# A change to a kernel

A Trainium2 kernel in Tile for eight cores. Each change is traced through the code before it is run; then its result is given, and at the end why.

## The inputs

From the reference program:

~~~python
D_MODEL = 1024
BATCH = 1
SEQ = 256
DEPTH = 2
HG_HEADS = 4
HG_DK = 128
HG_DV = 128
HG_WIDTH = HG_HEADS * HG_DV
HG_CHUNK = 64
DA_HEADS = 4
DA_HEAD_DIM = 64
DA_V_DIM = 2 * DA_HEAD_DIM
DA_WIDTH = DA_HEADS * DA_V_DIM
Q_BLOCK = 128
D_FF = 2816
N_EXPERTS = 8
TOP_K = 2
D_FF_EXPERT = 3584
N_DENSE = (DEPTH + 1) // 2
N_MOE = DEPTH // 2
ADA_CHUNKS = 6
EPS = 1e-6
IN_SIZES = (HG_HEADS * HG_DK, HG_HEADS * HG_DK, HG_WIDTH, HG_WIDTH,
            DA_HEADS * 2 * DA_HEAD_DIM, DA_HEADS * 2 * DA_HEAD_DIM, DA_WIDTH,
            D_MODEL, D_MODEL)
D_IN = sum(IN_SIZES)
kernel_name = "hybrid_hgrn2_diffattn_moe_adaln"
_drawn_inputs = setup_float32
def setup_float32(seed: int = 0) -> dict:
    key = jax.random.key(0)
    ks = jax.random.split(key, 24)
    f32 = jnp.float32
    D = D_MODEL
    def nrm(k, shape, scale):
        return jax.random.normal(k, shape, f32) * scale
    def gain(k, shape):
        return 1.0 + 0.05 * jax.random.normal(k, shape, f32)
    return {
        "x": nrm(ks[0], (BATCH, SEQ, D), 1.0),
        "c": nrm(ks[1], (BATCH, D), 1.0),
        "ada_w": nrm(ks[2], (DEPTH, D, ADA_CHUNKS * D), 0.5 * D ** -0.5),
        "ada_b": nrm(ks[3], (DEPTH, ADA_CHUNKS * D), 0.02),
        "norm_mix_g": gain(ks[4], (DEPTH, D)),
        "norm_ffn_g": gain(ks[5], (DEPTH, D)),
        "w_in": nrm(ks[6], (DEPTH, D, D_IN), D ** -0.5),
        "hgrn_lb_logits": nrm(ks[7], (DEPTH, HG_HEADS * HG_DK), 0.5),
        "hgrn_norm_g": gain(ks[8], (DEPTH, HG_DV)),
        "da_qnorm_g": gain(ks[9], (DEPTH, DA_HEAD_DIM)),
        "da_knorm_g": gain(ks[10], (DEPTH, DA_HEAD_DIM)),
        "da_lambda": nrm(ks[11], (DEPTH, 4, DA_HEAD_DIM), 0.1),
        "da_subln_g": gain(ks[12], (DEPTH, DA_V_DIM)),
        "w_branch_a": nrm(ks[13], (DEPTH, HG_WIDTH, D), HG_WIDTH ** -0.5),
        "w_branch_b": nrm(ks[14], (DEPTH, DA_WIDTH, D), DA_WIDTH ** -0.5),
        "w_out": nrm(ks[15], (DEPTH, D, D), D ** -0.5),
        "ffn_w1": nrm(ks[16], (N_DENSE, D, D_FF), D ** -0.5),
        "ffn_w3": nrm(ks[17], (N_DENSE, D, D_FF), D ** -0.5),
        "ffn_w2": nrm(ks[18], (N_DENSE, D_FF, D), D_FF ** -0.5),
        "moe_router": nrm(ks[19], (N_MOE, D, N_EXPERTS), D ** -0.5),
        "moe_w1": nrm(ks[20], (N_MOE, N_EXPERTS, D, D_FF_EXPERT), D ** -0.5),
        "moe_w3": nrm(ks[21], (N_MOE, N_EXPERTS, D, D_FF_EXPERT), D ** -0.5),
        "moe_w2": nrm(ks[22], (N_MOE, N_EXPERTS, D_FF_EXPERT, D), D_FF_EXPERT ** -0.5),
    }
def setup_float32(seed=0):
    import zlib
    import numpy as np
    out = dict(_drawn_inputs(seed))
    spreads = {}
    factors = {'hgrn_norm_g': 4.492,
     'da_qnorm_g': 5.262,
     'da_knorm_g': 4.406,
     'da_lambda': 2.669,
     'da_subln_g': 4.607}
    for name, (base, spread) in spreads.items():
        noise = np.random.default_rng([zlib.crc32(name.encode()), seed]).standard_normal(out[name].shape)
        drawn = base * np.exp(spread * noise) if base else spread * noise
        out[name] = __import__('jax').numpy.asarray(drawn.astype(out[name].dtype))
    for name, factor in factors.items():
        out[name] = (out[name] * factor).astype(out[name].dtype)
    return out
def setup_inputs():
    return {k: jnp.asarray(v).astype(jnp.bfloat16) for k, v in setup_float32(0).items()}
~~~

## The kernel

This version passes the check below. Parts that the changes do not touch are left out, as marked.

~~~python
import math
import numpy as np
import ml_dtypes
import concourse.bass as bass
from concourse import mybir
G8 = [list(range(8))]
BF = mybir.dt.bfloat16
FH = mybir.dt.float16
F32 = mybir.dt.float32
I32 = mybir.dt.int32
A = mybir.ActivationFunctionType
O = mybir.AluOpType
# ... lines 13 to 61 left out
def kernel(tc, ins, outs):
    nc = tc.nc
    V, S, P, T = nc.vector, nc.scalar, nc.gpsimd, nc.tensor
    out = outs[0]
    pid = nc.partition_id()
# ... lines 67 to 69 left out
    with tc.sbuf_pool(name="cst", bufs=1) as cst, \
# ... lines 71 to 73 left out
        def psum(dt=F32):
            return pp.tile([128, 512 if dt == F32 else 1024], dt, name="psb", tag="psb")
        def after(inst, marker):
            if marker is not None:
                tc.add_manual_dep(inst.ins, marker.ins.name, mybir.DependencyInfo(mybir.DependencyClass.Sync, mybir.DependencyReason.DATA),
                                  reason="weight stream pacing")
        acts, pend = [], []
        def order_only(inst, prev):
            tc.add_manual_dep(inst.ins, prev.ins.name, mybir.DependencyInfo(mybir.DependencyClass.NoSync, mybir.DependencyReason.SCHED_ONLY),
                              reason="activation table order")
        def act(*a, **kw):
            inst = S.activation(*a, **kw)
            for p in pend:
                order_only(inst, p)
            acts.append(inst)
            if len(acts) > 3:
                pend.clear()
            return inst
# ... lines 92 to 107 left out
        def kp(ap):
            return ap.rearrange("(k p) c -> p k c", p=128)
# ... lines 110 to 112 left out
        def piece(key, off, n, c, src, parts=128):
            pieces.append((key, off, n, c, src, parts))
        def add_ada(l):
            src = kp(ins["ada_w"][l])
            for h in range(2):
                piece(f"ada{l}{h}", 0, 4, 768, src[:, 4 * h:4 * h + 4])
        def add_win(l):
            src = kp(ins["w_in"][l])
            base = (pid % 4) * 128 + (pid // 4) * 2048
            for j in (1, 0, 2, 3):
                piece(f"wA{l}", 1024 * j, 8, 128, src[:, :, bass.ds(base + 512 * j, 128)])
            for j in range(2):
                piece(f"wB{l}", 1024 * j, 8, 128, src[:, :, bass.ds(pid * 128 + 3584 + 1024 * j, 128)])
        def add_out(l):
# ... lines 127 to 132 stand in the diff
        piece("f1", 0, 8, 352, kp(ins["ffn_w1"][0]))
        piece("f3", 0, 8, 352, kp(ins["ffn_w3"][0]))
# ... lines 135 to 146 stand in the diff
                piece(f"d{c}", 2048 * h, 2, 1024, kp(ins["moe_w2"][0, 0, r0:r0 + 256]))
        ptr = [0]
        def stream(n, marker=None):
            for _ in range(n):
                if ptr[0] >= len(pieces):
                    return
                key, off, k, c, src, parts = pieces[ptr[0]]
                if key not in ring_tiles and len(order) >= RING and order[len(order) - RING] not in consumed:
                    return
                ptr[0] += 1
                dst = view(key, k, c, off)
                if parts < 128:
                    dst = dst[0:parts]
                after(nc.sync.dma_start(out=dst, in_=src), marker)
# ... lines 161 to 166 left out
        nc.sync.dma_start(out=crow[:], in_=ins["c"][0].rearrange("(k p) -> k p", p=128))
        nc.scalar.dma_start(out=cB[:], in_=tb_b[:, :])
        stream(1)
        R_AB, R_NM, R_NF, R_HG, R_SL, R_LB, R_QN, R_KN, R_LV = 8, 20, 36, 52, 54, 56, 58, 60, 62
        nc.scalar.dma_start(out=rows[8:20, :], in_=ins["ada_b"].rearrange("l (j p) -> (l j) p", p=128))
        nc.scalar.dma_start(out=rows[20:36, :], in_=ins["norm_mix_g"].rearrange("l (j p) -> (l j) p", p=128))
        nc.scalar.dma_start(out=rows[36:52, :], in_=ins["norm_ffn_g"].rearrange("l (j p) -> (l j) p", p=128))
        stream(1)
        xes = tc.sbuf_pool(name="entry", bufs=1)
        xe = xes.__enter__()
        xt = xe.tile([128, 2, 1024], BF, name="xt")
# ... lines 178 to 197 stand in the diff
        iota1 = cB[:, 384:512]
        maskt = cB[:, 512:704].rearrange("p (l t) -> p l t", t=32)
# ... lines 200 to 202 left out
        ones = onest[:]
# ... lines 204 to 207 left out
        idh = cst.tile([128, 128], FH, name="idh")
        V.tensor_copy(idh[:], ident)
        cF = cst.tile([128, 128], F32, name="cF")
        P.tensor_copy(cF[:], ident)
        vec = cst.tile([128, 128], F32, name="vec")
        ps = psum(dt=BF)
        T.transpose(ps[:, 0:8], crow[:], ident[0:8, 0:8])
        tmp = cst.tile([128, 4, 8], F32, name="cst_tmp")
        V.tensor_copy(tmp[:, 3], ps[:, 0:8])
        act(tmp[:, 0], tmp[:, 3], A.Exp, scale=-1.0)
        V.tensor_scalar(tmp[:, 1], tmp[:, 0], 1e18, 1.0, O.min, O.add)
        V.reciprocal(tmp[:, 2], tmp[:, 1])
        cs = cst.tile([128, 8], FH, name="cs")
        V.tensor_tensor(cs[:], tmp[:, 3], tmp[:, 2], O.mult)
        ps = psum(dt=BF)
        T.transpose(ps[:, 0:128], rows[:], ident)
        V.tensor_copy(vec[:, 8:52], ps[:, 8:52])
        onehot = cst.tile([128, 8], F32, name="onehot")
        V.tensor_copy(onehot[:], cP[:, 0:8])
        agt = {}
        for n, sh, dt in (("ada0", [128, 8, 6], F32), ("ada1", [128, 8, 6], F32), ("o", [128, 8, 256], FH), ("y", [128, 8, 256], FH),
                          ("x", [128, 8, 154], F32), ("f", [128, 8, 256], BF)):
            agt[n] = wk.tile(sh, dt, name="ag_" + n)
        agv = {n: agt[n][:] for n in ("ada0", "ada1", "o", "y", "f")}
        agv["x"] = agt["x"][:, :, 0:130]
        agv["r"] = agt["x"][:]
        agv["m"] = agt["f"][:].rearrange("p r (t c) -> p r t c", t=2)
        agv["z"] = agt["o"][:].bitcast(BF).rearrange("p r f -> p (r f)").rearrange("p (t d) -> p t d", t=2)
        nsem = 13
        with tc.collective(replica_groups=G8, shared_outs=[t[:] for t in agt.values()], sems=nsem) as cc:
            sem_i = [0]
            def gather(name, src, repeat="R p f -> S p R f", rearrange=None, sizes=None):
                sem = cc.sems[sem_i[0]]
                sem_i[0] += 1
                dst = agv[name]
                if rearrange:
                    inc = cc.remote_dma_broadcast_einops(dst, src, remote_sem=sem, rearrange=rearrange)
                else:
# ... lines 246 to 252 stand in the diff
                        for k in range(4):
                            T.matmul(ps[:, 6 * h + j:6 * h + j + 1], view(f"ada{l}{h}", 4, 768)[:, k, 128 * j:128 * j + 128],
                                     cs[:, 4 * h + k:4 * h + k + 1], start=k == 0, stop=k == 3)
                done(f"ada{l}0", f"ada{l}1")
                mine = wk.tile([128, 6], F32, name="ada_m", tag=f"ada_m{l}")
                adb = wk.tile([128, 6], F32, name="ada_b", tag=f"ada_b{l}")
# ... lines 259 to 264 stand in the diff
                V.scalar_tensor_tensor(res[:, 1], fv[:, 4], 1.0, vec[:, R_NF + 8 * l:R_NF + 8 * l + 8], O.add, O.mult)
                shb = cst.tile([128, 2, 8], FH, name=f"shb{l}")
                V.tensor_copy(shb[:], fv[:, 0:4:3])
                own_t = cst.tile([128, 5, 8], F32, name=f"ownt{l}")
                oh = onehot[:].unsqueeze(1).broadcast_to([128, 2, 8])
                V.tensor_tensor(own_t[:, 0:2], res[:], oh, O.mult)
                V.tensor_tensor(own_t[:, 2:4], fv[:, 2:6:3], oh, O.mult)
                V.tensor_tensor(own_t[:, 4], fv[:, 3], onehot[:], O.mult)
# ... lines 273 to 279 stand in the diff
            for t in range(2):
                act(xsq[:], xt[:, t], A.Square, accum_out=st[:, t:t + 1])
            act(st[:, 2:4], st[:, 0:2], A.Ln, scale=1.0 / 1024, bias=epst[:])
            act(st[:, 2:4], st[:, 2:4], A.Exp, scale=-0.5)
# ... lines 284 to 305 stand in the diff
            lvv = vec[:, R_LV:R_LV + 8].rearrange("p (l b) -> p l b", b=2)
            lamp = cst.tile([128, 4], F32, name="lamp")
# ... lines 308 to 312 left out
            for i in range(2):
                T.matmul(ps[:, 0:4], ones, lampb[:, i], start=i == 0, stop=i == 1)
            lams = cst.tile([128, 4], F32, name="lams")
            act(lams[:], ps[:, 0:4], A.Exp)
            nlam = cst.tile([128, 2], F32, name="nlam")
            lam_init = [0.8 - 0.6 * math.exp(-0.3 * l) for l in range(2)]
            gq = cst.tile([128, 2], F32, name="gq")
            gsl = cst.tile([128, 2], F32, name="gsl")
            V.tensor_scalar(gq[:], vec[:, R_QN:R_QN + 2], 0.125, None, O.mult)
            for l in range(2):
                V.tensor_tensor(nlam[:, l:l + 1], lams[:, 2 * l + 1:2 * l + 2], lams[:, 2 * l:2 * l + 1], O.subtract)
                V.tensor_scalar(nlam[:, l:l + 1], nlam[:, l:l + 1], -lam_init[l], None, O.add)
                V.tensor_scalar(gsl[:, l:l + 1], vec[:, R_SL + l:R_SL + l + 1], 1.0 - lam_init[l], None, O.mult)
            lb = cst.tile([128, 4], F32, name="lb")
            V.tensor_tensor(lb[:, 0:1], vec[:, R_LB:R_LB + 1], vec[:, R_LB + 1:R_LB + 2], O.subtract)
            act(lb[:, 1:2], lb[:, 0:1], A.Exp)
            V.tensor_scalar(lb[:, 1:2], lb[:, 1:2], 1.0, None, O.add)
            V.reciprocal(lb[:, 2:3], lb[:, 1:2])
            V.tensor_scalar(lb[:, 3:4], lb[:, 2:3], -1.0, 1.0, O.mult, O.add)
            lnp = cst.tile([128, 1], F32, name="lnp")
            act(lnp[:], lb[:, 3:4], A.Ln)
            def rstd_from(dst, src, n):
                act(dst, src, A.Ln, scale=1.0 / n, bias=epst[:])
                return act(dst, dst, A.Exp, scale=-0.5)
            def bcast_rstd(full, tag):
                tot = wk.tile([128, 2], F32, name="tot", tag="tot" + tag)
                V.tensor_reduce(tot[:], full[:, :, 128:130].rearrange("p r t -> p t r"), X, O.add)
                rstd_from(tot[:], tot[:], 1024)
                rep = wk.tile([128, 2, 128], FH, name="rep", tag="rep")
                V.tensor_copy(rep[:], tot[:].unsqueeze(2).broadcast_to([128, 2, 128]))
                ps = psum()
                for t in range(2):
                    T.matmul(ps[:, 128 * t:128 * t + 128], rep[:, t], idh[:], start=True, stop=True)
                R = wk.tile([128, 256], F32, name="R", tag="R")
                act(R[:], ps[:, 0:256], A.Copy)
                return R
            def send_x(a_own):
                pay = wk.tile([128, 130], F32, name="pay", tag="pay")
                V.tensor_scalar(pay[:].bitcast(FH)[:, 0:256], xr[:], a_own, None, O.mult)
                sq = wk.tile([128, 256], BF, name="sqx", tag="sqx")
                act(sq[:], xr[:], A.Square)
                ps = psum()
                for t in range(2):
# ... lines 356 to 366 stand in the diff
            def mixer(l, hsrc, R, bias_sh):
# ... lines 368 to 375 stand in the diff
                if R is not None:
                    psb = psum()
                    for j in range(6):
                        for k in range(8):
# ... lines 380 to 385 stand in the diff
                    first = None
                    for k in range(8):
# ... lines 388 to 390 left out
                def block_ev(j, ps):
                    if R is None:
                        act(dst[j], ps[:, 0:256], A.Copy)
                    else:
                        t = wk.tile([128, 256], F32, name="evt", tag=f"evt{j % 2}")
                        V.tensor_tensor(t[:], ps[:, 0:256], R[:], O.mult)
                        act(dst[j], t[:], A.Identity, bias=bias[:, j:j + 1])
                mk = None
                for j in (1, 0, 2, 3):
                    ps, m = block_mm(j)
# ... lines 401 to 429 stand in the diff
                V.tensor_tensor(ya[:, 0], psA[:, 0:256], sg[:, 0], O.mult)
# ... lines 431 to 456 stand in the diff
                V.scalar_tensor_tensor(na, z, -1.0, z, O.mult, O.min)
                act(e, na, A.Exp)
                act(ln, e, A.Ln, bias=1.0)
# ... lines 460 to 463 left out
                act(f[:], ls, A.Exp)
                if l == 0:
                    V.tensor_tensor_scan(b2[:, 1], onesf[:], ls, 0.0, O.mult, O.add)
                    V.tensor_tensor(kd[:], ls, z, O.subtract)
                    act(qk[:, 0], kd[:], A.Exp)
                else:
                    V.tensor_tensor(kd[:], ls, z, O.subtract)
                    V.tensor_scalar(f[:], f[:], lb[:, 3:4], lb[:, 2:3], O.mult, O.add)
                    V.tensor_scalar(f[:], f[:], 1e-18, None, O.max)
                    act(ls, f[:], A.Ln)
                    act(qk[:, 0], kd[:], A.Exp, bias=lnp[:])
                    V.tensor_tensor_scan(b2[:, 1], onesf[:], ls, 0.0, O.mult, O.add)
                V.tensor_scalar(b2[:, 0], b2[:, 1], -1.0, None, O.mult)
                D = wk.tile([128, 7, 256], F32, name="hgD")
                F = wk.tile([128, 7, 256], FH, name="hgF")
                Wl = wk.tile([128, 8, 256], FH, name="hgW")
                def halves(tile, h, mid):
                    n = 128 // h
                    if mid:
                        return bass.AP(tile[:].tensor, h - 1, [[512, 128], [2 * h, n], [256, 2], [0, h]])
                    return bass.AP(tile[:].tensor, 0, [[512, 128], [2 * h, n], [256 + h, 2], [1, h]])
                def lv(t, i, h):
                    return t[:, i].rearrange("p (n a b) -> p n a b", a=2, b=h)
                hs = [B // 2 for B in LV]
                for i in range(7):
# ... lines 489 to 506 stand in the diff
                    o0 = 128 * t
                    T.matmul(psS[0:64, 128 + 64 * t:192 + 64 * t], Wl[:, 1, o0:o0 + 64], Wl[:, 1, o0 + 64:o0 + 128], start=True, stop=True)
                for t in range(2):
                    for hh in range(2):
                        o0 = 128 * t + 64 * hh
                        T.matmul(psS[64 * hh:64 * hh + 32, 256 + 32 * t:288 + 32 * t], Wl[:, 2, o0:o0 + 32], Wl[:, 2, o0 + 32:o0 + 64], start=True, stop=True)
                Sv = STt[:].rearrange("p (a c) -> p a c", a=3)[:, 0:3:2]
                act(Sv[0:64, :, 64:128], psS[0:64, 128:256].rearrange("p (a c) -> p a c", a=2), A.Copy)
# ... lines 515 to 521 stand in the diff
                        pr = slice(32 * (j % 4), 32 * (j % 4) + 32)
                        cr = slice(32 * j, 32 * j + 32)
                        if i == 5:
                            lh, rh = qk[:, 0, cr], qk[:, 1, cr]
                        elif i == 4:
                            lh, rh = qk[:, 0, cr], Wl[:, 7, cr]
# ... lines 528 to 532 left out
                Gr = wk.tile([128, 2, 32], FH, name="hgGr")
                with nc.allow_low_precision(reason="the masks are disjoint: one term of each sum is not zero"):
                    V.tensor_reduce(Gr[:], Gm[:].rearrange("p l t c -> p t c l"), X, O.add)
                Sd = wk.tile([128, 2, 128], FH, name="hgSd")
# ... lines 537 to 545 stand in the diff
                    T.matmul(pso[:, 128 * t:128 * t + 128], vt[:, t], Sd[:, t], start=False, stop=t == 1)
                sq = wk.tile([128, 256], BF, name="hsqh")
                act(sq[:], pso[:, 0:256], A.Square)
                og = wk.tile([128, 256], F32, name="og_h")
                V.scalar_tensor_tensor(og[:], pso[:, 0:256], vec[:, R_HG + l:R_HG + l + 1], gs[:], O.mult, O.mult)
                ps = psS
                T.matmul(ps[:, 0:256], ones, sq[:], start=True, stop=True)
# ... lines 553 to 564 stand in the diff
                V.tensor_copy(vt[:], psv[:, 0:256].rearrange("p (t c) -> p t c", t=2))
                sc = wk.tile([128, 2, 384], F32, name="sc")
                mx = wk.tile([128, 4], F32, name="mx")
                lsum = wk.tile([128, 4], F32, name="lsum")
# ... lines 569 to 575 stand in the diff
                    for i in range(2):
                        cr = slice(128 * i, 128 + 256 * i)
                        V.tensor_reduce(mx[:, 2 * c + i:2 * c + i + 1], sc[:, c, cr], X, O.max, negate=True)
                        act(pe[:, c, cr], sc[:, c, cr], A.Exp, bias=mx[:, 2 * c + i:2 * c + i + 1],
# ... lines 580 to 583 left out
                w = wk.tile([128, 384], FH, name="wda")
                for i in range(2):
# ... lines 586 to 596 stand in the diff
                sq = wk.tile([128, 256], BF, name="hsqo")
                act(sq[:], pso[:, 0:256], A.Square)
                ps = psq
                T.matmul(ps[:, 0:256], ones, sq[:], start=True, stop=True)
                og = wk.tile([128, 256], F32, name="og_d")
                V.tensor_scalar(og[:], pso[:, 0:256], gsl[:, l:l + 1], None, O.mult)
                rs = wk.tile([128, 256], F32, name="hrso")
# ... lines 604 to 617 stand in the diff
                return view(("f1", "f3")[i], 8, 352)
            psb = psum()
            for i in range(2):
                for j in range(3):
                    for k in range(8):
                        T.matmul(psb[0:cw[j], 3 * i + j:3 * i + j + 1], fw(i)[:, k, 128 * j:128 * j + cw[j]], AD0["shb"][:, 1, k:k + 1],
# ... lines 624 to 628 left out
            with tc.sbuf_pool(name="ffp", bufs=1, reuse_waits="tile") as wf:
                table(SET_SILU)
                hid = wf.tile([128, 3, 256], BF, name="hid")
                mk = None
                for j in range(3):
                    c = cw[j]
                    tt = wf.tile([128, 2, 256], F32, name="ftt", tag=f"ftt{j}")
                    for i in range(2):
                        ps = psum()
                        for k in range(8):
                            m = T.matmul(ps[0:c, 0:256], fw(i)[:, k, 128 * j:128 * j + c], xa[:, k, 0:256], start=k == 0, stop=k == 7)
                            mk = mk or m
                        V.tensor_tensor(tt[0:c, i], ps[0:c, 0:256], Rf[0:c], O.mult)
                    act(tt[0:c, 0], tt[0:c, 0], A.Silu, bias=fb[0:c, j:j + 1])
# ... lines 643 to 649 stand in the diff
                    ps = psum()
# ... lines 651 to 654 left out
                        V.tensor_copy(fo[:, d], ps[:, 0:256])
# ... lines 656 to 680 stand in the diff
            sq = wk.tile([128, 256], BF, name="sqx", tag="sqx")
            act(sq[:], xr[:], A.Square)
            shr = wk.tile([128, 128], FH, name="shr")
            V.tensor_copy(shr[:], AD1["own"][:, 4:5].broadcast_to([128, 128]))
            pst = psum(dt=FH)
            for t in range(2):
                T.transpose(pst[:, 128 * t:128 * t + 128], xa2[:, 128 * t:128 * t + 128], idh[:])
            psl = psum()
            T.matmul(psl[:, 18:26], shr[:], rt[:], start=True, stop=True)
            for t in range(2):
                T.matmul(psl[:, 9 * t:9 * t + 8], xa2[:, 128 * t:128 * t + 128], rt[:], start=True, stop=True)
                T.matmul(psl[:, 9 * t + 8:9 * t + 9], sq[:, 128 * t:128 * t + 128], ones[:, 0:1], start=True, stop=True)
# ... lines 693 to 698 stand in the diff
                V.tensor_reduce(red[:], rf[:, :, 128:154].rearrange("p r c -> p c r"), X, O.add)
# ... lines 700 to 703 left out
                for t in range(2):
                    V.scalar_tensor_tensor(lg[:, t], rv[:, t, 0:8], rstd[:, t:t + 1], red[:, 18:26], O.mult, O.add)
# ... lines 706 to 711 left out
                V.tensor_reduce(rr[:, :, 0], owl[:], X, O.add)
# ... lines 713 to 717 left out
                T.matmul(psp[:, 1:2], ones, msk[:, 0:1], start=False, stop=True)
                T.matmul(psp[:, 2:3], ones, msk[:, 0:1], start=True, stop=False)
                T.matmul(psp[:, 2:3], ones, msk[:, 1:2], start=False, stop=True)
                pm = wm.tile([128, 4], F32, name="pm")
                V.scalar_tensor_tensor(pm[:, 0:2], psp[:, 0:2], 1.0, msk[:], O.add, O.mult)
                V.tensor_scalar(pm[:, 2:4], pm[:, 0:2], -128.0, None, O.add)
                cnt = wm.tile([128, 1], I32, name="cnt")
                V.tensor_copy(cnt[:], psp[:, 2:3])
                Psel = wm.tile([128, 2, 128], FH, name="Psel")
                for t in range(2):
                    V.tensor_scalar(Psel[:, t], iota1, pm[:, t:t + 1], rstd[:, t:t + 1], O.is_equal, O.mult)
                V.tensor_tensor(rr[:, :, 0], rr[:, :, 0], m8[:, :, 0], O.subtract)
                V.tensor_tensor(rr[:, :, 2], m8[:, :, 1], m8[:, :, 0], O.subtract)
                act(rr[:, :, 0:3:2], rr[:, :, 0:3:2], A.Exp)
                V.tensor_scalar(rr[:, :, 2], rr[:, :, 2], 1.0, None, O.add)
# ... lines 733 to 735 left out
                hE = wm.tile([128, 8, 128], FH, name="hE")
                def select(dst, P_):
                    mk = None
                    for h in range(2):
                        ps = psum()
                        for k in range(4):
                            for t in range(2):
                                m = T.matmul(ps[:, 128 * k:128 * k + 128], rx[:, 4 * h + k, 128 * t:128 * t + 128], P_[:, t], start=t == 0, stop=t == 1)
                                mk = mk or m
# ... lines 745 to 752 stand in the diff
                        V.tensor_scalar(Pc[:, t], iota1, pm[:, off + t:off + t + 1], rr[:, t, 3:4], O.is_equal, O.mult)
                    psc = psum(dt=BF)
                    for t in range(2):
                        T.transpose(psc[:, 128 * t:128 * t + 128], Pc[:, t], ident)
# ... lines 757 to 761 left out
                for c in range(7):
                    wg, wu = view(f"g{c}", 8, 512), view(f"u{c}", 8, 512)
                    pg, pu = psum(), psum()
                    for (p_, w_) in ((pg, wg), (pu, wu)):
                        for j in range(4):
                            for k in range(8):
                                T.matmul(p_[:, 128 * j:128 * j + 128], w_[:, k, 128 * j:128 * j + 128], hE[:, k], start=k == 0, stop=k == 7)
# ... lines 769 to 772 left out
                    stream(200)
# ... lines 774 to 776 left out
                with tc.If(nrt > 128):
                    overflow(tc, nc, ins, wm, psum, pm, rstd, rr, iota1, select, ptrans, yov)
# ... lines 779 to 817 left out
    V, S, T = nc.vector, nc.scalar, nc.tensor
# ... lines 819 to 851 left out
~~~

## The check

Each version is built for the chip and then run in the instruction-level simulator with its race detector on. The run must end, and the outputs must be finite and agree with the reference within bounds. A version can fail by a data race, a semaphore race, a deadlock, NaN or inf, wrong values, a read of memory that it has not written, or a refusal by the build. The simulator fills memory that was never written with NaN and refuses most reads of bytes that still belong to an earlier tile. Tile gives a tile its slot at its first write; tiles of one tag take their slots in the order in which the code first writes them, while other ready work may be reordered; a deadlock over slots is found when the kernel is built.

## Change 1, to the kernel above

~~~diff
--- before.py
+++ after.py
@@ -127,6 +127,10 @@
             piece(f"wB{l}", 2048, 4, 128, kp(ins["w_branch_a"][l]))
             piece(f"wB{l}", 2560, 4, 128, kp(ins["w_branch_b"][l]))
             piece(f"wB{l}", 3072, 8, 128, ins["w_out"][l].rearrange("(p k) c -> p k c", k=8))
+        def add_gu(c):
+            for nm, w in (("g", "moe_w1"), ("u", "moe_w3")):
+                for h in range(2):
+                    piece(f"{nm}{c}", 2048 * h, 4, 512, kp(ins[w][0, 0])[:, 4 * h:4 * h + 4, 512 * c:512 * c + 512])
         add_ada(0)
         add_win(0)
         add_out(0)
@@ -135,12 +139,12 @@
         piece("f2", 0, 2, 1024, kp(ins["ffn_w2"][0, 0:256]))
         piece("f2", 2048, 1, 1024, ins["ffn_w2"][0, 256:352].unsqueeze(1), 96)
         add_ada(1)
+        add_gu(0)
+        add_gu(1)
         add_win(1)
         add_out(1)
-        for c in range(7):
-            for nm, w in (("g", "moe_w1"), ("u", "moe_w3")):
-                for h in range(2):
-                    piece(f"{nm}{c}", 2048 * h, 4, 512, kp(ins[w][0, 0])[:, 4 * h:4 * h + 4, 512 * c:512 * c + 512])
+        for c in range(2, 7):
+            add_gu(c)
         for c in range(7):
             for h in range(2):
                 r0 = 512 * c + 256 * h
@@ -178,20 +182,18 @@
         nc.sync.dma_start(out=xt[:], in_=ins["x"][0].rearrange("(t p) d -> p t d", p=128))
         xo = xe.tile([128, 2, 128], BF, name="xo")
         nc.scalar.dma_start(out=cP[:], in_=tb_p[bass.ds(pid, 1)].rearrange("o p c -> (o p) c"))
-        stream(4)
         rows2 = cst.tile([128, 128], BF, name="rows2")
         P.memset(rows2[:], 0.0)
-        nc.scalar.dma_start(out=rows2[52:54, :], in_=ins["hgrn_norm_g"][:, :])
-        nc.scalar.dma_start(out=rows2[54:56, :], in_=ins["da_subln_g"][:, :])
-        nc.scalar.dma_start(out=rows2[56:58, :], in_=ins["hgrn_lb_logits"][:, :])
+        nc.gpsimd.dma_start(out=rows2[52:54, :], in_=ins["hgrn_norm_g"][:, :])
+        nc.gpsimd.dma_start(out=rows2[54:56, :], in_=ins["da_subln_g"][:, :])
+        nc.gpsimd.dma_start(out=rows2[56:58, :], in_=ins["hgrn_lb_logits"][:, :])
         for R_, nm in ((R_QN, "da_qnorm_g"), (R_KN, "da_knorm_g")):
-            nc.scalar.dma_start(out=rows2[R_:R_ + 2, :].rearrange("l (h d) -> l h d", h=2),
+            nc.gpsimd.dma_start(out=rows2[R_:R_ + 2, :].rearrange("l (h d) -> l h d", h=2),
                                 in_=ins[nm][:, :].unsqueeze(1).broadcast_to([2, 2, 64]))
-        nc.scalar.dma_start(out=rows2[62:70, 0:64], in_=ins["da_lambda"].rearrange("l a d -> (l a) d"))
+        nc.gpsimd.dma_start(out=rows2[62:70, 0:64], in_=ins["da_lambda"].rearrange("l a d -> (l a) d"))
         rt = cst.tile([128, 8], BF, name="rt")
-        nc.scalar.dma_start(out=rt[:], in_=ins["moe_router"][0])
-        stream(2)
-        nc.sync.dma_start(out=xo[:], in_=ins["x"][0].rearrange("(t p) d -> p t d", p=128)[:, :, bass.ds(pid * 128, 128)])
+        nc.gpsimd.dma_start(out=rt[:], in_=ins["moe_router"][0])
+        stream(1)
         ident = cB[:, 0:128]
         bones = cB[:, 128:256]
         triu = cB[:, 256:384]
@@ -246,7 +248,7 @@
                     inc = cc.remote_dma_broadcast_einops(dst, src, remote_sem=sem, repeat=repeat, sizes=sizes)
                 cc.wait_inc(sem, inc, acquire=[dst])
                 return dst
-            def ada_layer(l):
+            def ada_layer(l, hook=None):
                 ps = psum()
                 for h in range(2):
                     for j in range(6):
@@ -259,6 +261,7 @@
                 V.tensor_tensor(adb[:], ps[:, 0:6], vec[:, R_AB + 6 * l:R_AB + 6 * l + 6], O.add)
                 V.tensor_tensor(mine[:], ps[:, 6:12], adb[:], O.add)
                 full = gather(f"ada{l}", mine[:])
+                hook and hook(cc.last_trigger)
                 fv = full.rearrange("p r j -> p (r j)").rearrange("p (c k) -> p c k", k=8)
                 res = cst.tile([128, 2, 8], F32, name=f"adaA{l}")
                 V.scalar_tensor_tensor(res[:, 0], fv[:, 1], 1.0, vec[:, R_NM + 8 * l:R_NM + 8 * l + 8], O.add, O.mult)
@@ -273,7 +276,11 @@
                 own = cst.tile([128, 5], F32, name=f"own{l}")
                 V.tensor_reduce(own[:], own_t[:], X, O.add)
                 return dict(fv=fv, a=res, shb=shb, own=own)
-            AD0 = ada_layer(0)
+            def start_rest(trig):
+                stream(3, trig)
+                after(nc.sync.dma_start(out=xo[:], in_=ins["x"][0].rearrange("(t p) d -> p t d", p=128)[:, :, bass.ds(pid * 128, 128)]), trig)
+                stream(17, trig)
+            AD0 = ada_layer(0, start_rest)
             AD = {0: AD0}
             xsq = xe.tile([128, 1024], BF, name="xsq")
             st = xe.tile([128, 4], F32, name="st")
@@ -284,22 +291,22 @@
             xn = xe.tile([128, 2, 1024], FH, name="xn")
             for t in range(2):
                 V.tensor_scalar(xn[:, t], xt[:, t], st[:, 2 + t:3 + t], None, O.mult)
-            xr = wk.tile([128, 256], F32, name="xr")
+            hT = xe.tile([128, 8, 256], FH, name="hT")
+            pts = [psum(dt=FH) for _ in range(2)]
+            for k in range(8):
+                for t in range(2):
+                    T.transpose(pts[k // 4][:, 256 * (k % 4) + 128 * t:256 * (k % 4) + 128 * t + 128], xn[:, t, 128 * k:128 * k + 128], idh[:])
             ps = psum(dt=BF)
             for t in range(2):
                 T.transpose(ps[:, 128 * t:128 * t + 128], xo[:, t], ident)
+            for k in (0, 4, 1, 5, 2, 6, 3, 7):
+                pv = pts[k // 4][:, 256 * (k % 4):256 * (k % 4) + 256]
+                if k >= 4:
+                    act(hT[:, k], pv, A.Identity, scale=AD0["a"][:, 0, k:k + 1], bias=AD0["fv"][:, 0, k:k + 1])
+                else:
+                    V.tensor_scalar(hT[:, k], pv, AD0["a"][:, 0, k:k + 1], AD0["fv"][:, 0, k:k + 1], O.mult, O.add)
+            xr = wk.tile([128, 256], F32, name="xr")
             V.tensor_copy(xr[:], ps[:, 0:256])
-            hT = xe.tile([128, 8, 256], FH, name="hT")
-            for k in range(8):
-                if k % 4 == 0:
-                    ps = psum(dt=FH)
-                pv = ps[:].rearrange("p (k t) -> p k t", k=4)
-                for t in range(2):
-                    T.transpose(pv[:, k % 4, 128 * t:128 * t + 128], xn[:, t, 128 * k:128 * k + 128], idh[:])
-                if k % 2:
-                    act(hT[:, k], pv[:, k % 4], A.Identity, scale=AD0["a"][:, 0, k:k + 1], bias=AD0["fv"][:, 0, k:k + 1])
-                else:
-                    V.tensor_scalar(hT[:, k], pv[:, k % 4], AD0["a"][:, 0, k:k + 1], AD0["fv"][:, 0, k:k + 1], O.mult, O.add)
             ps = psum(dt=BF)
             T.transpose(ps[:, 0:128], rows2[:], ident)
             V.tensor_copy(vec[:, 52:128], ps[:, 52:128])
@@ -356,11 +363,8 @@
                     T.matmul(ps[:, t:t + 1], sq[:, 128 * t:128 * t + 128], ones[:, 0:1], start=True, stop=True)
                 V.tensor_copy(pay[:, 128:130], ps[:, 0:2])
                 return gather("x", pay[:])
-            def sigmoid(dst, x, bias=None):
-                if bias is None:
-                    act(dst, x, A.Exp, scale=-1.0)
-                else:
-                    act(dst, x, A.Exp, scale=-1.0, bias=bias)
+            def sigmoid(dst, x, prev):
+                order_only(act(dst, x, A.Exp, scale=-1.0), prev)
                 V.tensor_scalar(dst, dst, 1e18, 1.0, O.min, O.add)
                 act(dst, dst, A.Ln)
                 act(dst, dst, A.Exp, scale=-1.0)
@@ -368,8 +372,7 @@
                 pj = wk.tile([128, 2, 256], F32, name="pj", tag="pj")
                 qk = wk.tile([128, 2, 256], FH, name="qk", tag="qk")
                 vb = wk.tile([128, 256], FH, name="vb", tag="vb")
-                gt = wk.tile([128, 2, 256], F32, name="gt", tag="gt")
-                dst = [qk[:, 1], pj[:, 0], vb[:], pj[:, 1], gt[:, 0], gt[:, 1]]
+                dst = [qk[:, 1], pj[:, 0], vb[:], pj[:, 1]]
                 bias = None
                 def wcol(j):
                     return view(f"wA{l}", 8, 128, 1024 * j) if j < 4 else view(f"wB{l}", 8, 128, 1024 * (j - 4))
@@ -380,6 +383,8 @@
                             T.matmul(psb[:, j:j + 1], wcol(j)[:, k], bias_sh[:, k:k + 1], start=k == 0, stop=k == 7)
                     bias = wk.tile([128, 6], F32, name="pbias")
                     V.tensor_copy(bias[:], psb[:, 0:6])
+                    nbias = wk.tile([128, 6], F32, name="pnbias")
+                    V.tensor_scalar(nbias[:], bias[:], -1.0, None, O.mult)
                     R = R()
                 def block_mm(j):
                     ps = psum()
@@ -401,29 +406,40 @@
                     block_ev(j, ps)
                     mk = mk or m
                 done(f"wA{l}")
+                pa = [psum(), psum(), psum()]
+                for p_ in pa:
+                    T.matmul(p_[:, 0:1], ident, ones[:, 0:1], start=True, stop=True)
                 ps4 = block_mm(4)[0]
                 ps5 = block_mm(5)[0]
                 op = wk.tile([128, 256], FH, name="op", tag="op")
-                yield mk
                 with tc.If(pid < 4) as cmp:
                     with tc.sbuf_pool(name=f"hgp{l}", bufs=1, reuse_waits="tile") as ph:
-                        hg_body(l, pj, qk, vb, op, ph)
+                        hg_body(l, pj, qk, vb, op, pa, ph)
                 with cmp.Else():
                     with tc.sbuf_pool(name=f"dap{l}", bufs=1, reuse_waits="tile") as ph:
-                        da_body(l, pj, qk, vb, op, ph)
+                        da_body(l, pj, qk, vb, op, pa, ph)
                 oall = gather("o", op[:])
-                block_ev(4, ps4)
-                block_ev(5, ps5)
+                trig = cc.last_trigger
+                yield trig
                 sg = wk.tile([128, 2, 256], F32, name="sg", tag="sg")
-                sigmoid(sg[:], gt[:])
+                for i, p_ in enumerate((ps4, ps5)):
+                    if R is None:
+                        m = act(sg[:, i], p_[:, 0:256], A.Exp, scale=-1.0)
+                    else:
+                        m = V.tensor_tensor(sg[:, i], p_[:, 0:256], R[:], O.mult)
+                        act(sg[:, i], sg[:, i], A.Exp, scale=-1.0, bias=nbias[:, 4 + i:5 + i])
+                    after(m, trig)
+                V.tensor_scalar(sg[:], sg[:], 1e18, 1.0, O.min, O.add)
+                act(sg[:], sg[:], A.Ln)
+                act(sg[:], sg[:], A.Exp, scale=-1.0)
                 wpa = view(f"wB{l}", 8, 128, 2048)
                 wo = view(f"wB{l}", 8, 128, 3072)
-                psA = psum()
+                psA = pa[0]
                 mk = None
                 for k in range(4):
                     m = T.matmul(psA[:, 0:256], wpa[:, k], oall[:, k], start=k == 0, stop=k == 3)
                     mk = mk or m
-                psB = psum()
+                psB = pa[1]
                 for k in range(4, 8):
                     T.matmul(psB[:, 0:256], wpa[:, k], oall[:, k], start=k == 4, stop=k == 7)
                 ya = wk.tile([128, 2, 256], F32, name="ya", tag="ya")
@@ -431,26 +447,25 @@
                 V.tensor_tensor(ya[:, 1], psB[:, 0:256], sg[:, 1], O.mult)
                 yb = wk.tile([128, 256], FH, name="yb", tag="yb")
                 V.tensor_tensor(yb[:], ya[:, 0], ya[:, 1], O.add)
-                yield mk
                 yall = gather("y", yb[:], repeat="R (a b) f -> S (R a) b f", sizes={"b": 8})
-                ps = psum()
+                yield cc.last_trigger
+                ps = pa[2]
                 mk = None
                 for k in range(8):
                     m = T.matmul(ps[:, 0:256], wo[:, k], yall[:, k], start=k == 0, stop=k == 7)
                     mk = mk or m
                 done(f"wB{l}")
                 V.scalar_tensor_tensor(xr[:], ps[:, 0:256], AD[l]["own"][:, 2:3], xr[:], O.mult, O.add)
-                yield mk
-            def head_norm(wk, o, n, lhsT, gain, dst, tag):
+                yield None
+            def head_norm(wk, o, n, lhsT, gain, dst, ps, tag):
                 sq = wk.tile([128, 256], BF, name="hsq", tag="hsq" + tag)
                 act(sq[:], o, A.Square)
-                ps = psum()
                 T.matmul(ps[:, 0:256], lhsT, sq[:], start=True, stop=True)
                 rs = wk.tile([128, 256], F32, name="hrs", tag="hrs" + tag)
                 rstd_from(rs[:], ps[:, 0:256], n)
                 V.scalar_tensor_tensor(dst, o, gain, rs[:], O.mult, O.mult)
                 return ps
-            def hg_body(l, pj, qk, vb, op, wk):
+            def hg_body(l, pj, qk, vb, op, pa, wk):
                 z, g = pj[:, 0], pj[:, 1]
                 a = wk.tile([128, 4, 256], F32, name="hga")
                 na, e, ln, ls = a[:, 0], a[:, 1], a[:, 2], a[:, 3]
@@ -489,18 +504,18 @@
                     (P if i >= 5 else V).tensor_tensor(lv(D, i, hs[i]), halves(b2, hs[i], False), halves(b2, hs[i], True), O.subtract)
                     if i in (0, 2, 4, 6):
                         i0 = max(i - 1, 0)
-                        act(F[:, i0:i + 1], D[:, i0:i + 1], A.Exp)
+                        lastF = act(F[:, i0:i + 1], D[:, i0:i + 1], A.Exp)
                         for m in range(i0, i + 1):
                             V.tensor_tensor(lv(Wl, m, hs[m]), lv(F, m, hs[m]), halves(qk, hs[m], False), O.mult)
                 P.tensor_tensor(Wl[:, 7], f[:], qk[:, 1], O.mult)
                 STt = wk.tile([128, 384], FH, name="hgST")
                 P.memset(STt[:], 0.0)
-                psv = psum(dt=FH)
+                psv = pa[2][:].bitcast(FH)[:, 512:1024]
                 for t in range(2):
                     T.transpose(psv[:, 128 * t:128 * t + 128], vb[:, 128 * t:128 * t + 128], idh[:])
                 vt = wk.tile([128, 2, 128], FH, name="vt_h")
                 V.tensor_copy(vt[:], psv[:, 0:256].rearrange("p (t c) -> p t c", t=2))
-                psS = psum()
+                psS = pa[0]
                 T.matmul(psS[:, 0:128], Wl[:, 0, 0:128], Wl[:, 0, 128:256], start=True, stop=True)
                 act(STt[:, 128:256], psS[:, 0:128], A.Copy)
                 for t in range(2):
@@ -515,7 +530,7 @@
                 for hh in range(2):
                     act(Sv[64 * hh:64 * hh + 32, :, 64 * hh + 32:64 * hh + 64],
                         psS[64 * hh:64 * hh + 32, 256:320].rearrange("p (a c) -> p a c", a=2), A.Copy)
-                psG = psum()
+                psG = pa[1]
                 Gv = psG[:, 0:384].rearrange("p (l t c) -> p l t c", l=6, t=2)
                 for i in (5, 0, 1, 2, 3, 4):
                     for j in range(8):
@@ -537,9 +552,9 @@
                 V.tensor_tensor(Sd[:].rearrange("p t (j c) -> p t j c", c=32), Gr[:].unsqueeze(2).broadcast_to([128, 2, 4, 32]),
                                 cB[:, 704:708].unsqueeze(1).unsqueeze(3).broadcast_to([128, 2, 4, 32]), O.mult)
                 gs = wk.tile([128, 256], F32, name="gs_h")
-                sigmoid(gs[:], g)
+                sigmoid(gs[:], g, lastF)
                 P.tensor_tensor(gs[:], gs[:], g, O.mult)
-                pso = psum()
+                pso = pa[2]
                 T.matmul(pso[:, 0:256], vt[:, 0], STt[:, 0:256], start=True, stop=False)
                 T.matmul(pso[:, 128:256], vt[:, 1], STt[:, 256:384], start=False, stop=False)
                 for t in range(2):
@@ -553,12 +568,12 @@
                 rs = wk.tile([128, 256], F32, name="hrsh")
                 rstd_from(rs[:], ps[:, 0:256], 128)
                 V.tensor_tensor(op[:], og[:], rs[:], O.mult)
-            def da_body(l, pj, qk, vb, op, wk):
+            def da_body(l, pj, qk, vb, op, pa, wk):
                 qn = wk.tile([128, 256], FH, name="qn")
                 kn = wk.tile([128, 256], FH, name="kn")
-                psk = head_norm(wk, pj[:, 0], 64, bones, vec[:, R_KN + l:R_KN + l + 1], kn[:], "k")
-                psq = head_norm(wk, qk[:, 1], 64, bones, gq[:, l:l + 1], qn[:], "q")
-                psv = psum(dt=FH)
+                psk = head_norm(wk, pj[:, 0], 64, bones, vec[:, R_KN + l:R_KN + l + 1], kn[:], pa[0], "k")
+                psq = head_norm(wk, qk[:, 1], 64, bones, gq[:, l:l + 1], qn[:], pa[1], "q")
+                psv = pa[2][:].bitcast(FH)
                 for t in range(2):
                     T.transpose(psv[:, 128 * t:128 * t + 128], vb[:, 128 * t:128 * t + 128], idh[:])
                 vt = wk.tile([128, 2, 128], FH, name="vt_d")
@@ -569,7 +584,7 @@
                 pe = wk.tile([128, 2, 384], F32, name="pexp")
                 for c in range(2):
                     pr = slice(64 * c, 64 * c + 64)
-                    ps = psum()
+                    ps = (psk, psq)[c]
                     T.matmul(ps[:, 0:128], qn[pr, 0:128], kn[pr, 0:128], start=True, stop=True)
                     T.matmul(ps[:, 128:384], qn[pr, 128:256], kn[pr, :], start=True, stop=True)
                     V.tensor_tensor(sc[:, c], ps[:, 0:384], abias, O.add)
@@ -586,11 +601,11 @@
                     cr = slice(128 * i, 128 + 256 * i)
                     V.tensor_scalar(pe[:, 1, cr], pe[:, 1, cr], rl[:, 2 + i:3 + i], None, O.mult)
                     V.scalar_tensor_tensor(w[:, cr], pe[:, 0, cr], rl[:, i:i + 1], pe[:, 1, cr], O.mult, O.add)
-                psw = psum(dt=FH)
+                psw = psv[:, 512:896]
                 for i in range(3):
                     T.transpose(psw[:, 128 * i:128 * i + 128], w[:, 128 * i:128 * i + 128], idh[:])
                 wT = wk.tile([128, 384], FH, name="wT")
-                V.tensor_copy(wT[:], psw[:, 0:384])
+                V.tensor_copy(wT[:], psw)
                 pso = psk
                 T.matmul(pso[:, 0:256], vt[:, 0], wT[:, 0:256], start=True, stop=False)
                 T.matmul(pso[:, 128:256], vt[:, 1], wT[:, 256:384], start=False, stop=True)
@@ -604,14 +619,13 @@
                 rstd_from(rs[:], ps[:, 0:256], 128)
                 V.tensor_tensor(op[:], og[:], rs[:], O.mult)
             mx0 = mixer(0, hT, None, None)
-            mk = next(mx0)
-            stream(9, mk)
-            mk = next(mx0)
+            stream(2, next(mx0))
+            stream(2, next(mx0))
+            AD[1] = AD1 = ada_layer(1)
+            next(mx0)
             xes.__exit__(None, None, None)
-            stream(1, mk)
-            mk = next(mx0)
-            stream(1, mk)
             xa32 = send_x(AD0["own"][:, 1:2])
+            stream(6, cc.last_trigger)
             xa = agt["x"][:].bitcast(FH)
             cw = [128, 128, 96]
             def fw(i):
@@ -643,7 +657,6 @@
                     V.scalar_tensor_tensor(hid[0:c, j], tt[0:c, 1], fb[0:c, 3 + j:4 + j], tt[0:c, 0], O.add, O.mult)
                 table(SET_LN)
                 done("f1", "f3")
-                stream(5, mk)
                 fo = wf.tile([128, 8, 256], BF, name="fo")
                 f2 = view("f2", 3, 1024)
                 for d in range(8):
@@ -656,25 +669,20 @@
                     else:
                         act(fo[:, d], ps[:, 0:256], A.Copy)
                 done("f2")
-                AD1 = ada_layer(1)
-                AD[1] = AD1
                 fr = gather("f", fo[:], rearrange="R p S f -> S p R f")
+                stream(4, cc.last_trigger)
             ps = psum()
             mk = None
             for r in range(8):
                 m = T.matmul(ps[:, 0:256], ident, fr[:, r], start=r == 0, stop=r == 7)
                 mk = mk or m
             V.scalar_tensor_tensor(xr[:], ps[:, 0:256], AD0["own"][:, 3:4], xr[:], O.mult, O.add)
-            stream(4, mk)
             xa32 = send_x(AD1["own"][:, 0:1])
-            xa = agt["x"][:].bitcast(FH)
+            stream(15, cc.last_trigger)
             mx1 = mixer(1, xa, lambda: bcast_rstd(xa32, "m"), AD1["shb"][:, 0])
-            mk = next(mx1)
-            stream(9, mk)
-            mk = next(mx1)
-            stream(1, mk)
-            mk = next(mx1)
-            stream(1, mk)
+            stream(2, next(mx1))
+            stream(2, next(mx1))
+            next(mx1)
             pay = wk.tile([128, 154], F32, name="payr")
             xa2 = wk.tile([128, 256], FH, name="xa2")
             V.tensor_scalar(xa2[:], xr[:], AD1["own"][:, 1:2], None, O.mult)
@@ -693,6 +701,7 @@
             act(pay[:].bitcast(FH)[:, 0:256], pst[:, 0:256], A.Copy)
             V.tensor_copy(pay[:, 128:154], psl[:, 0:26])
             rf = gather("r", pay[:])
+            stream(200, cc.last_trigger)
             rx = rf.bitcast(FH)
             with tc.sbuf_pool(name="moe", bufs=1, reuse_waits="tile") as wm:
                 red = wm.tile([128, 26], F32, name="red")
@@ -745,8 +754,7 @@
                         V.tensor_tensor(dst[:, 4 * h:4 * h + 4], ps[:].rearrange("p (k c) -> p k c", k=4),
                                         AD1["fv"][:, 3, 4 * h:4 * h + 4].unsqueeze(2).broadcast_to([128, 4, 128]), O.add)
                     return mk
-                mk = select(hE, Psel)
-                stream(200, mk)
+                select(hE, Psel)
                 def ptrans(off):
                     Pc = wm.tile([128, 2, 128], BF, name="Pc", tag="Pc")
                     for t in range(2):
~~~

### Trace

1. The diff in order.
   - `add_gu` is added, and g0, u0, g1, u1 move before `add_win(1)` in `pieces`.
   - `rows2` and `rt` loads move to gpsimd; the `xo` load moves into a hook.
   - `ada_layer` gains `hook`; `start_rest` issues 3 pieces, `xo`, then 17 pieces, all after the ada0 trigger.
   - The entry transposes use two PSUM tiles `pts`, and `hT` is evacuated by ACT for k≥4 and Vector for k<4.
   - `sigmoid` takes `prev`; `gt` goes and `nbias` comes.
   - Three PSUM tiles `pa` are written before the If and serve both bodies and the three later products.
   - `sg` is computed from `ps4`, `ps5` after the "o" trigger; yields return triggers.
   - `ada_layer(1)` moves between "y" and the y product; stream counts change.

2. Piece table. ada0 has 2 pieces, wA0 4 (total 6), wB0 2+3 (11), f1 12, f3 13, f2 15, ada1 17, g0 19, u0 21, g1 23, u1 25, wA1 29, wB1 34. Does each consumer come after its last piece?
   - Two `stream(1)` calls give ada0, and the third gives one wA0 piece.
   - `stream(3, trig)` reaches 6, so wA0 is whole; `stream(17, trig)` reaches at most 23, so wB0, f1, f3, f2 and ada1 are covered if the ring admits them.

3. RING is on a left-out line, so the ring test is run for several sizes. Key indices: ada00 0, ada01 1, wA0 2, wB0 3, f1 4, f3 5, f2 6, ada10 7, ada11 8, g0 9, u0 10, g1 11, u1 12, wA1 13, wB1 14.
   - RING 10: at `start_rest`, keys 0 and 1 are consumed, so g1 (needs key 1) enters and the total is 23. After the first yield wA0 is done: u1 enters, 25. After the second, wA1 needs wB0, which is not done: still 25. `stream(6)` follows `done(wB0)`: wA1 enters, 29, and wB1 needs f1, so it stops. `stream(4)` gives 33. `stream(15)` gives the fifth wB1 piece and then g2, u2, g3, u3, stopping where key 19 needs g0. Total 42, before `mixer(1)` reads wA1 or wB1.
   - RING 8: totals 19, 21, 21, 23, 27, then 42, and layer 1 is again whole.
   - RING 11: 23, 25, 27, 33, 37, then onward, also whole.

4. Can the early g0..u1 tiles trap the ring? Every new key k demands that key k−RING is consumed, and the keys enter in order, so at most RING tiles are unconsumed when a key's first write is traced. g0 is read only in the MoE loop, but by then wA1 and wB1 are loaded. The MoE loop's `stream(200)` resumes as chunks end. No cycle follows.

5. Do the triggers on the sync queue form a cycle? The ada0 trigger needs `mine`, which needs only ada00 and ada01, issued earlier without a marker, plus `crow`, `cB` and `rows`. The "o" trigger needs wA0, whose first piece has no marker and whose other three are issued behind ada0's trigger only. The f weights, likewise, do not wait on f's trigger. Each marker precedes its DMA in code, and the payload of each marker needs only earlier pieces. Closed. `cc.last_trigger` comes from the builder and its definition is not printed; its use matches `marker.ins.name`.

6. `xo` is written under `start_rest`, which `AD0 = ada_layer(0, start_rest)` runs; its transposes are traced later. `xe` is still open. `rows2` is memset on gpsimd and then loaded by plain bf16 copies, whose overlap with the memset is a tracked write-after-write. gpsimd DMA of a plain broadcast source is legal. `vec[:, 52:128]` still reads after the transpose of `rows2`.

7. Entry transposes: k=0 goes to `pts[0]` 0..255, k=3 to 768..1023, k=4 to `pts[1]` 0..255, k=7 to 768..1023. Each bank holds 1024 FH columns, 2048 bytes, so all fit. Evacuation reads the same slices, with ACT only on `pts[1]` and Vector only on `pts[0]`; the two engines meet in no bank.

8. PSUM slots: `pa` takes three, `ps4`, `ps5` two, and the ada1 tile one: six live. The Trainium skill's PSUM page gives 8 banks per partition; the bufs count is left out. The old hg body held psv, psS, psG, pso, ps4, ps5 together, also six, so the new demand matches what was already fitted. In the bodies no `psum()` call remains, so nothing there waits for a slot. The one-column matmuls give `pa` its slots outside the If; that column is not read before being rewritten with start=True.

9. hg on `pa[2]`: `psv` covers FH columns 512..1023, bytes 1024..2047, and `pso` covers F32 columns 0..255, bytes 0..1023. Could a transpose land inside the `pso` accumulation and clear its bits, as the skill's PSUM page says of a 2-byte transpose? The first `pso` matmul reads `vt`, which is copied from both transposes; they complete earlier. `pa[0]` and `pa[1]` replace psS and psG with the same columns.

10. da: `psk` is `pa[0]`, `psq` is `pa[1]`. Scores overwrite `psk[:, 0:384]` only after `rstd_from` has read it, a tracked write-after-read that also follows from kn. `psw = psv[:, 512:896]` is 384 columns, equal to `wT`. `pso = psk` starts after `sc[:, 0]` has been read, since wT descends from it. `ps = psq` likewise.

11. Gates. Layer 0: exp(−x) read directly from PSUM, min 1e18, add 1, Ln, Exp(−·): sigmoid. Layer 1: ps·R, then exp(−(ps·R) + nbias) with nbias = −bias, columns 4 and 5: the same value. `nbias` exists whenever `R` does. `dst` has four entries and `block_ev` runs only for j in 0..3. `order_only(..., lastF)` links two ACT instructions in one branch, backward in code, so no cycle.

12. Remote buffers: does moving ada1 expose an overwrite? "ada1" has its own tile. The second "x" payload depends on `fr` from every core, and each core's `fo` depends on its `xa` reads. Layer 1's "o" comes after "x" gathers that follow every core's `oall` reads. Each gather takes its own `cc.sems` entry, and all cores trace the same order.

13. Lifetimes: `hT` is last read in `block_mm(5)`, before `xes.__exit__`. `AD1` is set before `send_x(AD1[...])` and the mixer's `AD[l]`. The dropped second `xa` is the same view. `gt` frees 2048 bytes against 24 for `pnbias`.

14. Forecast: no fault is found on the printed lines. The riskiest new access is the shared bank `pa[2]` of transposes and accumulation; `V.tensor_copy(vt[:], ...)` orders it. Left-out lines for RING and the trigger attribute leave some doubt. A pass is expected.

Verdict before the run: it passes the check (chance of passing: 80 in 100).

### Result

The version passed the check.

## Why change 1 passed

A near version deadlocked:

~~~text
concourse.bass_interp.DeadlockException: Deadlock detected!
Tile psb_452 (needed by I-411, BassTileConditionalBlock from kernel.py::412) is waiting for a slot of tag 'psb' (without tag= or offset=, a tile's tag is its name) of pool 'ps' (bufs=8); only 2 of that tag's slots are held (by psb_392, psb_401), but this control-flow block can't start until as many are free as its body uses.
If the tiles on a line above must be live at the same time, raise bufs= for their tag or give some of them another tag.
Core 0, ins I-617, InstRemoteDMABroadcastHostgenTriggerAnt from kernel.py::248 deadlocked waiting for instruction I-543, InstTensorTensor from kernel.py::568 to complete in instruction I-617
[cut]
~~~

From that version to this one (the hunks that bear on the fault; 3 others are left out):

~~~diff
--- before.py
+++ after.py
@@ -407,4 +407,7 @@
                     mk = mk or m
                 done(f"wA{l}")
+                pa = [psum(), psum(), psum()]
+                for p_ in pa:
+                    T.matmul(p_[:, 0:1], ident, ones[:, 0:1], start=True, stop=True)
                 ps4 = block_mm(4)[0]
                 ps5 = block_mm(5)[0]
@@ -412,8 +415,8 @@
                 with tc.If(pid < 4) as cmp:
                     with tc.sbuf_pool(name=f"hgp{l}", bufs=1, reuse_waits="tile") as ph:
-                        hg_body(l, pj, qk, vb, op, ph)
+                        hg_body(l, pj, qk, vb, op, pa, ph)
                 with cmp.Else():
                     with tc.sbuf_pool(name=f"dap{l}", bufs=1, reuse_waits="tile") as ph:
-                        da_body(l, pj, qk, vb, op, ph)
+                        da_body(l, pj, qk, vb, op, pa, ph)
                 oall = gather("o", op[:])
                 trig = cc.last_trigger
@@ -464,5 +466,5 @@
                 V.scalar_tensor_tensor(dst, o, gain, rs[:], O.mult, O.mult)
                 return ps
-            def hg_body(l, pj, qk, vb, op, wk):
+            def hg_body(l, pj, qk, vb, op, pa, wk):
                 z, g = pj[:, 0], pj[:, 1]
                 a = wk.tile([128, 4, 256], F32, name="hga")
@@ -509,10 +511,10 @@
                 STt = wk.tile([128, 384], FH, name="hgST")
                 P.memset(STt[:], 0.0)
-                psv = psum(dt=FH)
+                psv = pa[2][:].bitcast(FH)[:, 512:1024]
                 for t in range(2):
                     T.transpose(psv[:, 128 * t:128 * t + 128], vb[:, 128 * t:128 * t + 128], idh[:])
                 vt = wk.tile([128, 2, 128], FH, name="vt_h")
                 V.tensor_copy(vt[:], psv[:, 0:256].rearrange("p (t c) -> p t c", t=2))
-                psS = psum()
+                psS = pa[0]
                 T.matmul(psS[:, 0:128], Wl[:, 0, 0:128], Wl[:, 0, 128:256], start=True, stop=True)
                 act(STt[:, 128:256], psS[:, 0:128], A.Copy)
@@ -529,5 +531,5 @@
                     act(Sv[64 * hh:64 * hh + 32, :, 64 * hh + 32:64 * hh + 64],
                         psS[64 * hh:64 * hh + 32, 256:320].rearrange("p (a c) -> p a c", a=2), A.Copy)
-                psG = psum()
+                psG = pa[1]
                 Gv = psG[:, 0:384].rearrange("p (l t c) -> p l t c", l=6, t=2)
                 for i in (5, 0, 1, 2, 3, 4):
@@ -553,5 +555,5 @@
                 sigmoid(gs[:], g, lastF)
                 P.tensor_tensor(gs[:], gs[:], g, O.mult)
-                pso = psum()
+                pso = pa[2]
                 T.matmul(pso[:, 0:256], vt[:, 0], STt[:, 0:256], start=True, stop=False)
                 T.matmul(pso[:, 128:256], vt[:, 1], STt[:, 256:384], start=False, stop=False)
@@ -567,10 +569,10 @@
                 rstd_from(rs[:], ps[:, 0:256], 128)
                 V.tensor_tensor(op[:], og[:], rs[:], O.mult)
-            def da_body(l, pj, qk, vb, op, wk):
+            def da_body(l, pj, qk, vb, op, pa, wk):
                 qn = wk.tile([128, 256], FH, name="qn")
                 kn = wk.tile([128, 256], FH, name="kn")
-                psk = head_norm(wk, pj[:, 0], 64, bones, vec[:, R_KN + l:R_KN + l + 1], kn[:], "k")
-                psq = head_norm(wk, qk[:, 1], 64, bones, gq[:, l:l + 1], qn[:], "q")
-                psv = psum(dt=FH)
+                psk = head_norm(wk, pj[:, 0], 64, bones, vec[:, R_KN + l:R_KN + l + 1], kn[:], pa[0], "k")
+                psq = head_norm(wk, qk[:, 1], 64, bones, gq[:, l:l + 1], qn[:], pa[1], "q")
+                psv = pa[2][:].bitcast(FH)
                 for t in range(2):
                     T.transpose(psv[:, 128 * t:128 * t + 128], vb[:, 128 * t:128 * t + 128], idh[:])
@@ -583,5 +585,5 @@
                 for c in range(2):
                     pr = slice(64 * c, 64 * c + 64)
-                    ps = psum()
+                    ps = (psk, psq)[c]
                     T.matmul(ps[:, 0:128], qn[pr, 0:128], kn[pr, 0:128], start=True, stop=True)
                     T.matmul(ps[:, 128:384], qn[pr, 128:256], kn[pr, :], start=True, stop=True)
@@ -600,9 +602,9 @@
                     V.tensor_scalar(pe[:, 1, cr], pe[:, 1, cr], rl[:, 2 + i:3 + i], None, O.mult)
                     V.scalar_tensor_tensor(w[:, cr], pe[:, 0, cr], rl[:, i:i + 1], pe[:, 1, cr], O.mult, O.add)
-                psw = psum(dt=FH)
+                psw = psv[:, 512:896]
                 for i in range(3):
                     T.transpose(psw[:, 128 * i:128 * i + 128], w[:, 128 * i:128 * i + 128], idh[:])
                 wT = wk.tile([128, 384], FH, name="wT")
-                V.tensor_copy(wT[:], psw[:, 0:384])
+                V.tensor_copy(wT[:], psw)
                 pso = psk
                 T.matmul(pso[:, 0:256], vt[:, 0], wT[:, 0:256], start=True, stop=False)
~~~

The change could most easily have broken at the PSUM slots around `with tc.If(pid < 4) as cmp`. The mixer now holds `ps4` and `ps5` past the `o` gather, because the `sg` evacuation is tied to its trigger by `after(m, trig)`. That trigger needs `op`, which the branch bodies write.

In the near version the bodies still called `psum()`. Its message states the rule: the control-flow block "can't start until as many are free as its body uses", on tag `psb` with `bufs=8`. Two slots were held, by `psb_392` and `psb_401`, likely `ps4` and `ps5`. The block waited for slots, the remote-DMA trigger I-617 waited for I-543 (kernel.py::568), and the two held tiles could be released only after that trigger.

The message does not print the block's demand, but with two of eight slots held six were free, so the block asked for more than six. The printed da body alone made six calls (`psk`, `psq`, `psv`, two score tiles and `psw`) and the hg body four; how the block counts them is not shown.

Here `pa = [psum(), psum(), psum()]`, with `T.matmul(p_[:, 0:1], ident, ones[:, 0:1], start=True, stop=True)`, gives three tiles their slots before the If. The printed bodies use only those, so the block needs no new slot and the trigger can fire. The later products reuse `pa[0]`, `pa[1]`, `pa[2]`.

On a chip. No chip run of this version is shown, and a pass in the simulator leaves that open.

The trace in hindsight. The forecast was right. Step 8 decided it: `pa` takes its slots before the If and no `psum()` call remains in the printed bodies. It said "bufs count is left out"; the message prints `bufs=8`. It did not connect the need to `after(m, trig)`, which holds `ps4` and `ps5` across the block.

Step 3 has a false figure: "RING 8: totals 19, 21, 21, 23, 27, then 42". The last total is 38, because g3 (key 17) needs g0 (key 9), which is not yet consumed; layer 1 is whole at 34, so the conclusion stands.

Step 8's comparison is also false: "The old hg body held psv, psS, psG, pso, ps4, ps5 together, also six, so the new demand matches what was already fitted". It left out the da arm, and the near version, with the same `psum()` calls in its bodies and two slots held, could not start its block. In the old code nothing tied `block_ev(4, ps4)` and `block_ev(5, ps5)` to the trigger, so those tiles could be released before the block.

Steps 3 and 5 rested on left-out `RING` and unprinted `cc.last_trigger`; the pass settles both doubts for the simulator.

To carry over. When evacuation of a PSUM tile is made to wait for something that an If block produces, count the slots held across the block against the new tiles that its body uses, both arms together, since, as the message puts it, the block can't start until as many are free as its body uses.
